# Early square-root activation on ScalarE and reordered constant memsets on VectorE at the start of the first dense block

A Trainium2 kernel in raw Bass, reviewed for correctness before it was run.

## The reference

~~~python
import jax, jax.numpy as jnp
from jax import lax
import numpy as np
D_MODEL = 1024
BATCH = 1
SEQ = 1024
DEPTH = 2
MIX_WIDTH = D_MODEL
RWKV_WIDTH = MIX_WIDTH // 2
RWKV_HEAD = 64
RWKV_HEADS = RWKV_WIDTH // RWKV_HEAD
W_LORA = 64
A_LORA = 64
G_LORA = 128
LRU_WIDTH = MIX_WIDTH - RWKV_WIDTH
LRU_BLOCKS = 8
LRU_BLOCK = LRU_WIDTH // LRU_BLOCKS
LRU_CONV = 4
LRU_C = 8.0
S5_WIDTH = MIX_WIDTH
S5_GROUP = 16
S5_GROUPS = S5_WIDTH // S5_GROUP
S5_STATE = 64
D_FF = 2816
FFN_CONV = 3
NORM_EPS = 1e-6
GN_EPS = 64e-5
N_EVEN = (DEPTH + 1) // 2
N_ODD = DEPTH // 2
RWKV_SHIFT_COLS = 3 * RWKV_WIDTH + W_LORA + A_LORA + G_LORA
EVEN_IN_COLS = RWKV_SHIFT_COLS + 2 * LRU_WIDTH
kernel_name = "hybrid_rwkv7_rglru_s5_convffn"
def rms_norm(x, g):
    x32 = x.astype(jnp.float32)
    y = x32 * lax.rsqrt(jnp.mean(x32 * x32, axis=-1, keepdims=True) + NORM_EPS)
    return (y * g.astype(jnp.float32)).astype(x.dtype)
def causal_dwconv(x, w, b):
    k, c = w.shape
    y = lax.conv_general_dilated(x, w[:, None, :].astype(x.dtype), window_strides=(1,),
                                 padding=[(k - 1, 0)], dimension_numbers=('NWC', 'WIO', 'NWC'),
                                 feature_group_count=c)
    return y + b.astype(y.dtype)
def token_shift(p):
    return jnp.pad(p, ((0, 0), (1, 0), (0, 0)))[:, :-1]
def _lin_op(e1, e2):
    a1, b1 = e1
    a2, b2 = e2
    return a1 * a2, a2 * b1 + b2
def _cplx_op(e1, e2):
    a1r, a1i, b1r, b1i = e1
    a2r, a2i, b2r, b2i = e2
    return (a1r * a2r - a1i * a2i, a1r * a2i + a1i * a2r,
            a2r * b1r - a2i * b1i + b2r, a2r * b1i + a2i * b1r + b2i)
def wkv7(r, w, k, v, z, b):
    bn, s, h, n = r.shape
    def step(state, inp):
        r_t, w_t, k_t, v_t, z_t, b_t = inp
        sa = jnp.einsum('bhvk,bhk->bhv', state, z_t)
        state = (state * w_t[:, :, None, :] + sa[..., None] * b_t[:, :, None, :]
                 + v_t[..., None] * k_t[:, :, None, :])
        return state, jnp.einsum('bhvk,bhk->bhv', state, r_t)
    xs = tuple(jnp.swapaxes(t.astype(jnp.float32), 0, 1) for t in (r, w, k, v, z, b))
    state0 = jnp.zeros((bn, h, n, n), jnp.float32)
    _, ys = lax.scan(step, state0, xs)
    return jnp.swapaxes(ys, 0, 1)
def even_mixer(xn, w_in, mu, w0, w2, a0, a2, g2, k_k, k_a, r_k, ln_w, ln_b,
               conv_w, conv_b, gate_a_w, gate_a_b, gate_x_w, gate_x_b, lru_lambda, w_out):
    bn, s, _ = xn.shape
    f32 = jnp.float32
    rw = RWKV_WIDTH
    p = (xn @ w_in).astype(f32)
    pa = p[..., :RWKV_SHIFT_COLS]
    pa = pa + mu.astype(f32) * (token_shift(pa) - pa)
    r, k, v, wd, ad, gd = jnp.split(pa, [rw, 2 * rw, 3 * rw, 3 * rw + W_LORA, 3 * rw + W_LORA + A_LORA], axis=-1)
    w_log = -jax.nn.softplus(-(w0.astype(f32) + jnp.tanh(wd) @ w2.astype(f32))) - 0.5
    decay = jnp.exp(-jnp.exp(w_log))
    a = jax.nn.sigmoid(a0.astype(f32) + ad @ a2.astype(f32))
    g = jax.nn.sigmoid(gd) @ g2.astype(f32)
    hs = lambda t: t.reshape(bn, s, RWKV_HEADS, RWKV_HEAD)
    kk = hs(k * k_k.astype(f32))
    kk = kk / jnp.maximum(jnp.sqrt(jnp.sum(kk * kk, axis=-1, keepdims=True)), 1e-12)
    k = k * (1.0 + (a - 1.0) * k_a.astype(f32))
    y = wkv7(hs(r), hs(decay), hs(k), hs(v), -kk, kk * hs(a))
    mean = jnp.mean(y, axis=-1, keepdims=True)
    var = jnp.mean(jnp.square(y - mean), axis=-1, keepdims=True)
    y = ((y - mean) * lax.rsqrt(var + GN_EPS)).reshape(bn, s, rw) * ln_w.astype(f32) + ln_b.astype(f32)
    bonus = jnp.sum(hs(r) * hs(k) * r_k.astype(f32), axis=-1, keepdims=True) * hs(v)
    y_a = (y + bonus.reshape(bn, s, rw)) * g
    bx = p[..., RWKV_SHIFT_COLS:RWKV_SHIFT_COLS + LRU_WIDTH]
    bg = p[..., RWKV_SHIFT_COLS + LRU_WIDTH:]
    xc = causal_dwconv(bx, conv_w.astype(f32), conv_b.astype(f32))
    xb = xc.reshape(bn, s, LRU_BLOCKS, LRU_BLOCK)
    gr = jax.nn.sigmoid(jnp.einsum('bshi,hij->bshj', xb, gate_a_w.astype(f32)).reshape(bn, s, LRU_WIDTH) + gate_a_b.astype(f32))
    gi = jax.nn.sigmoid(jnp.einsum('bshi,hij->bshj', xb, gate_x_w.astype(f32)).reshape(bn, s, LRU_WIDTH) + gate_x_b.astype(f32))
    log_a = -LRU_C * gr * jax.nn.softplus(-lru_lambda.astype(f32))
    a_t = jnp.exp(log_a)
    u = xc * gi * jnp.sqrt(-jnp.expm1(2.0 * log_a))
    _, h = lax.associative_scan(_lin_op, (a_t, u), axis=1)
    y_b = h * jax.nn.gelu(bg)
    y_cat = jnp.concatenate([y_a, y_b], axis=-1).astype(xn.dtype)
    return y_cat @ w_out
def odd_mixer(xn, w_in, A_re, A_im, log_dt, B_re, B_im, C_re, C_im, D, w_glu):
    bn, s, _ = xn.shape
    f32 = jnp.float32
    u = (xn @ w_in).astype(f32)
    ug = u.reshape(bn, s, S5_GROUPS, S5_GROUP)
    lam_re = jnp.minimum(A_re.astype(f32), -1e-4)
    lam_im = A_im.astype(f32)
    dt = jnp.exp(log_dt.astype(f32))[:, None]
    mag = jnp.exp(lam_re * dt)
    ab_re = mag * jnp.cos(lam_im * dt)
    ab_im = mag * jnp.sin(lam_im * dt)
    den = lam_re * lam_re + lam_im * lam_im
    zr = ab_re - 1.0
    q_re = (zr * lam_re + ab_im * lam_im) / den
    q_im = (ab_im * lam_re - zr * lam_im) / den
    b_re = B_re.astype(f32)
    b_im = B_im.astype(f32)
    bb_re = q_re[..., None] * b_re - q_im[..., None] * b_im
    bb_im = q_re[..., None] * b_im + q_im[..., None] * b_re
    bu_re = jnp.einsum('bsgc,gnc->bsgn', ug, bb_re)
    bu_im = jnp.einsum('bsgc,gnc->bsgn', ug, bb_im)
    a_re = jnp.broadcast_to(ab_re[None, None], (1, s, S5_GROUPS, S5_STATE))
    a_im = jnp.broadcast_to(ab_im[None, None], (1, s, S5_GROUPS, S5_STATE))
    _, _, st_re, st_im = lax.associative_scan(_cplx_op, (a_re, a_im, bu_re, bu_im), axis=1)
    y = (jnp.einsum('gcn,bsgn->bsgc', C_re.astype(f32), st_re)
         - jnp.einsum('gcn,bsgn->bsgc', C_im.astype(f32), st_im)).reshape(bn, s, S5_WIDTH)
    y = jax.nn.gelu(y + D.astype(f32) * u).astype(xn.dtype)
    val, gate = jnp.split(y @ w_glu, 2, axis=-1)
    return val * jax.nn.sigmoid(gate)
def conv_ffn(xn, w_up, conv_w, conv_b, w_down):
    h = causal_dwconv(xn @ w_up, conv_w, conv_b)
    gate, val = jnp.split(h, 2, axis=-1)
    return (jax.nn.silu(gate) * val) @ w_down
def setup_inputs(seed: int = 0) -> dict:
    key = jax.random.key(seed)
    ks = iter(jax.random.split(key, 64))
    f32 = jnp.float32
    nrm = lambda shape, scale: jax.random.normal(next(ks), shape, f32) * scale
    uni = lambda shape, lo, hi: jax.random.uniform(next(ks), shape, f32, lo, hi)
    rw = RWKV_WIDTH
    inp = {}
    inp['x'] = nrm((BATCH, SEQ, D_MODEL), 1.0)
    inp['e_norm_g'] = 1.0 + nrm((N_EVEN, D_MODEL), 0.02)
    inp['e_w_in'] = nrm((N_EVEN, D_MODEL, EVEN_IN_COLS), D_MODEL ** -0.5)
    inp['e_mu'] = uni((N_EVEN, RWKV_SHIFT_COLS), 0.0, 1.0)
    inp['e_w0'] = uni((N_EVEN, rw), -6.0, -1.0)
    inp['e_w2'] = nrm((N_EVEN, W_LORA, rw), 0.1 * W_LORA ** -0.5)
    inp['e_a0'] = nrm((N_EVEN, rw), 0.1)
    inp['e_a2'] = nrm((N_EVEN, A_LORA, rw), 0.1 * A_LORA ** -0.5)
    inp['e_g2'] = nrm((N_EVEN, G_LORA, rw), G_LORA ** -0.5)
    inp['e_k_k'] = 0.85 + nrm((N_EVEN, rw), 0.02)
    inp['e_k_a'] = 1.0 + nrm((N_EVEN, rw), 0.02)
    inp['e_r_k'] = nrm((N_EVEN, RWKV_HEADS, RWKV_HEAD), 0.1)
    inp['e_ln_w'] = 1.0 + nrm((N_EVEN, rw), 0.02)
    inp['e_ln_b'] = nrm((N_EVEN, rw), 0.02)
    inp['e_conv_w'] = nrm((N_EVEN, LRU_CONV, LRU_WIDTH), LRU_CONV ** -0.5)
    inp['e_conv_b'] = nrm((N_EVEN, LRU_WIDTH), 0.02)
    inp['e_gate_a_w'] = nrm((N_EVEN, LRU_BLOCKS, LRU_BLOCK, LRU_BLOCK), LRU_BLOCK ** -0.5)
    inp['e_gate_a_b'] = nrm((N_EVEN, LRU_WIDTH), 0.02)
    inp['e_gate_x_w'] = nrm((N_EVEN, LRU_BLOCKS, LRU_BLOCK, LRU_BLOCK), LRU_BLOCK ** -0.5)
    inp['e_gate_x_b'] = nrm((N_EVEN, LRU_WIDTH), 0.02)
    a_c = uni((N_EVEN, LRU_WIDTH), 0.9, 0.999)
    a_base = a_c ** (1.0 / LRU_C)
    inp['e_lru_lambda'] = jnp.log(a_base) - jnp.log1p(-a_base)
    inp['e_w_out'] = nrm((N_EVEN, MIX_WIDTH, D_MODEL), MIX_WIDTH ** -0.5)
    n_idx = jnp.arange(S5_STATE, dtype=f32)
    inp['o_norm_g'] = 1.0 + nrm((N_ODD, D_MODEL), 0.02)
    inp['o_w_in'] = nrm((N_ODD, D_MODEL, S5_WIDTH), D_MODEL ** -0.5)
    inp['o_A_re'] = -0.5 + nrm((N_ODD, S5_GROUPS, S5_STATE), 0.01)
    inp['o_A_im'] = jnp.pi * n_idx + nrm((N_ODD, S5_GROUPS, S5_STATE), 0.01)
    inp['o_log_dt'] = uni((N_ODD, S5_GROUPS), float(np.log(1e-3)), float(np.log(1e-1)))
    inp['o_B_re'] = nrm((N_ODD, S5_GROUPS, S5_STATE, S5_GROUP), (2 * S5_GROUP) ** -0.5)
    inp['o_B_im'] = nrm((N_ODD, S5_GROUPS, S5_STATE, S5_GROUP), (2 * S5_GROUP) ** -0.5)
    inp['o_C_re'] = nrm((N_ODD, S5_GROUPS, S5_GROUP, S5_STATE), S5_STATE ** -0.5)
    inp['o_C_im'] = nrm((N_ODD, S5_GROUPS, S5_GROUP, S5_STATE), S5_STATE ** -0.5)
    inp['o_D'] = nrm((N_ODD, S5_WIDTH), 1.0)
    inp['o_w_glu'] = nrm((N_ODD, S5_WIDTH, 2 * D_MODEL), S5_WIDTH ** -0.5)
    inp['f_norm_g'] = 1.0 + nrm((DEPTH, D_MODEL), 0.02)
    inp['f_w_up'] = nrm((DEPTH, D_MODEL, 2 * D_FF), D_MODEL ** -0.5)
    inp['f_conv_w'] = nrm((DEPTH, FFN_CONV, 2 * D_FF), FFN_CONV ** -0.5)
    inp['f_conv_b'] = nrm((DEPTH, 2 * D_FF), 0.02)
    inp['f_w_down'] = nrm((DEPTH, D_FF, D_MODEL), D_FF ** -0.5)
    inp['final_norm_g'] = 1.0 + nrm((D_MODEL,), 0.02)
    return inp
def reference(x, e_norm_g, e_w_in, e_mu, e_w0, e_w2, e_a0, e_a2, e_g2, e_k_k, e_k_a, e_r_k,
              e_ln_w, e_ln_b, e_conv_w, e_conv_b, e_gate_a_w, e_gate_a_b, e_gate_x_w, e_gate_x_b,
              e_lru_lambda, e_w_out, o_norm_g, o_w_in, o_A_re, o_A_im, o_log_dt, o_B_re, o_B_im,
              o_C_re, o_C_im, o_D, o_w_glu, f_norm_g, f_w_up, f_conv_w, f_conv_b, f_w_down,
              final_norm_g):
    for i in range(DEPTH):
        j = i // 2
        if i % 2 == 0:
            x = x + even_mixer(rms_norm(x, e_norm_g[j]), e_w_in[j], e_mu[j], e_w0[j], e_w2[j],
                               e_a0[j], e_a2[j], e_g2[j], e_k_k[j], e_k_a[j], e_r_k[j],
                               e_ln_w[j], e_ln_b[j], e_conv_w[j], e_conv_b[j],
                               e_gate_a_w[j], e_gate_a_b[j], e_gate_x_w[j], e_gate_x_b[j],
                               e_lru_lambda[j], e_w_out[j])
        else:
            x = x + odd_mixer(rms_norm(x, o_norm_g[j]), o_w_in[j], o_A_re[j], o_A_im[j],
                              o_log_dt[j], o_B_re[j], o_B_im[j], o_C_re[j], o_C_im[j],
                              o_D[j], o_w_glu[j])
        x = x + conv_ffn(rms_norm(x, f_norm_g[i]), f_w_up[i], f_conv_w[i], f_conv_b[i], f_w_down[i])
    return rms_norm(x, final_norm_g)
_drawn_inputs = setup_inputs
def setup_inputs(seed=0):
    import zlib
    import numpy as np
    out = dict(_drawn_inputs(seed))
    spreads = {}
    factors = {'e_norm_g': 2.889,
     'e_w2': 23.197,
     'e_a0': 3.09,
     'e_a2': 3.301,
     'e_k_k': 56.16,
     'e_k_a': 6.126,
     'e_ln_w': 53.008,
     'e_ln_b': 51.639,
     'e_gate_a_b': 44.881,
     'e_gate_x_b': 33.765,
     'o_norm_g': 50.02,
     'o_A_re': 64.0,
     'o_B_re': 3.168,
     'o_B_im': 3.1,
     'o_C_re': 3.139,
     'o_C_im': 3.131,
     'f_norm_g': 8.491,
     'f_conv_b': 8.352,
     'final_norm_g': 8.251,
     'e_conv_b': 3.41}
    for name, (base, spread) in spreads.items():
        noise = np.random.default_rng([zlib.crc32(name.encode()), seed]).standard_normal(out[name].shape)
        drawn = base * np.exp(spread * noise) if base else spread * noise
        out[name] = __import__('jax').numpy.asarray(drawn.astype(out[name].dtype))
    for name, factor in factors.items():
        out[name] = (out[name] * factor).astype(out[name].dtype)
    return out
~~~

## The kernel before

This version passed the check below.

Parts that the change does not touch are left out, as marked.

~~~python
import math
from contextlib import ExitStack
import concourse.bass as bass
from concourse import mybir
F32 = mybir.dt.float32
F32R = mybir.dt.float32r
ALU = mybir.AluOpType
ACT = mybir.ActivationFunctionType
P = 128
D_MODEL = 1024
SEQ = 1024
HALF = 512
DT = D_MODEL // P
RW = 512
RT = RW // P
HEAD = 64
HEADS = RW // HEAD
D_FF = 2816
FT = D_FF // P
FGROUP = FT // 2
NORM_EPS = 1e-6
GN_EPS = 64e-5
LRU_C = 8.0
EXP_MINUS_HALF = 0.6065306597126334
CH = 128
NCH = SEQ // CH
# ... lines 27 to 33 left out
COL = {}
# ... lines 35 to 41 left out
PCOLS = COL["f_conv_b"] + 2 * 2 * FT
# ... lines 43 to 45 left out
def trunk(nc, io, out):
    ctx = ExitStack()
    sems = {}
    def sem(name):
        if name not in sems:
            sems[name] = ctx.enter_context(nc.semaphore(name))
        return sems[name]
    def sb(scope, name, shape, dt=F32):
        return scope.enter_context(nc.sbuf_tensor(name, shape, dt))
    def ps(scope, name, shape):
        return scope.enter_context(nc.psum_tensor(name, shape, F32))
# ... lines 57 to 91 left out
    ones_row = sb(ctx, "ones_row", [SEQ // P, P])
    norm_eps = sb(ctx, "norm_eps", [P, 1])
    def col(name, k=0):
        return prm[:, COL[name] + k:COL[name] + k + 1]
# ... lines 96 to 99 left out
    TB = SEQ // P
# ... lines 101 to 107 left out
    KC = 4
# ... lines 109 to 165 left out
    EV = 22
    CONV0, GATE0 = 14, 18
    LRU_TILES = EV - CONV0
    p_even = sb(proj, "p_even", [P, EV, SEQ])
    P_EVEN_AT = nc.sbuf_base - 4 * EV * SEQ
    LEVELS = 7
    level_mask = sb(proj, "level_mask", [P, LEVELS, P])
    causal = sb(proj, "causal", [P, 2, P])
    TOP_AT = P_EVEN_AT + 4 * 43968
# ... lines 175 to 183 left out
    names = ("decay", "logsum", "grow", "a", "kk", "ksq", "k2", "rk")
    flat_temps = p_even[:, 18:22, :].rearrange("p c t -> p (c t)")
    T = {n: flat_temps[:, HALF * k:HALF * (k + 1)].rearrange("p (i t) -> p i t", i=RT)
         for k, n in enumerate(names)}
    y_sq = T["ksq"]
    y_last, norm_last = T["grow"], T["a"]
    B_TOK, K_TOK, V_TOK = 0, 1, 2
    EYE = 6 * RT + 1
    SUM_SCALE = 65536.0
# ... lines 193 to 209 left out
    def tokens(first, n, c):
        return p_even[:, first:first + n, bass.ds(c * CH, CH)]
    def tt(out_, a, b, op):
        return nc.vector.tensor_tensor(out_, a, b, op)
# ... lines 214 to 297 left out
    X_AT, XT_AT, MX_AT = ([1 + (2 * k + g) * RT for g in range(2)] for k in range(3))
# ... lines 299 to 391 left out
    def codes_act(act, c):
        wait(act, "lora", c, 3, back=1)
        up(nc.scalar.activation(lora_x[0:HEAD, :], p_even[0:HEAD, 12, bass.ds(c * CH, CH)], ACT.Tanh), "lora_in")
        up(nc.scalar.activation(lora_x[HEAD:P, :], p_even[HEAD:P, 12, bass.ds(c * CH, CH)], ACT.Copy), "lora_in")
        up(nc.scalar.activation(sig_g[:, :], p_even[:, 13, bass.ds(c * CH, CH)], ACT.Sigmoid), "lora_in")
    def sigmoids_act(act, c):
        wait(act, "biased", c, 1)
# ... lines 399 to 769 left out
    with ExitStack() as sc:
# ... lines 771 to 774 left out
        dn = Dense(sc, "e")
        x_stage = p_even[:, 6:14, :]
        xn = p_even[:, 14:22, :].rearrange("p b (c t) -> p b c t", t=P)
        rows = p_even[:, 3, 0:4 * P].rearrange("p (k c) -> p k c", c=P)
        gain_row = p_even[0:DT, 3, 4 * P:5 * P]
        gain = sb(sc, "x_gain", [P, DT])
        held_hi, held_lo = (nc.alloc_sbuf_tensor_at(f"held_{n}", [P, 2, KC, P], F32R, offset=P_EVEN_AT + 4 * SEQ * k)
                            for k, n in enumerate(("hi", "lo")))
        held_raw = p_even[:, 2, :].rearrange("p (s k n) -> p s k n", s=2, k=KC)
        x_sq = sb(sc, "x_sq", [P, TB])
        x_rstd = sb(sc, "x_rstd", [P, TB])
        x_diag = p_even[:, 4, 0:2 * P].rearrange("p (s t) -> p s t", s=2)
        x_ones = p_even[:, 4, 2 * P:3 * P]
        x_root_wide = p_even[:, 4, 3 * P:5 * P].rearrange("p (s t) -> p s t", s=2)
        def x_ps(b, h):
            return dn.acc[h][:, HALF:SEQ] if b % 2 else g_psum[0][:, h * HALF:(h + 1) * HALF]
# ... lines 791 to 794 left out
        IN_FLIGHT = 4
        x_loaded = [sem(f"x_loaded{s}") for s in range(IN_FLIGHT)]
        rows_loaded, pool_consts = sem("rows_loaded"), sem("pool_consts")
        x_consts = sem("norm_consts")
        x_turned, x_kept, x_root, x_inv, x_spread, x_scaled, x_hi, x_lo = (
            sem(n) for n in "x_turned x_kept x_root x_inv x_spread x_scaled x_hi x_lo".split())
# ... lines 801 to 808 left out
        poly = sb(sc, "lam_poly", [P, 4])
        same_block = p_even[:, 4, :].rearrange("p (k c) -> p k c", c=P)
        gw = p_even[:, 5, :].rearrange("p (g c j) -> p g c j", g=2, c=4)
        g_r, g_i, a_t, th = (p_even[:, 6 + 2 * k:8 + 2 * k, :] for k in range(4))
        lam_exp, decay_ready = sem("lam_exp"), sem("decay_ready")
        masks_done = sem("masks_done")
# ... lines 815 to 823 left out
        with nc.Block() as block:
# ... lines 825 to 906 left out
                                                    pattern=[[1 << k, P >> k], [0, 1 << k]], channel_multiplier=-1))
                def causal_masks():
                    link.run(pool.memset(causal[:, :, :], 1.0))
                    for k in range(2):
                        link.run(pool.affine_select(out=causal[:, k, :], in_=causal[:, k, :], compare_op=ALU.is_ge, fill=0.0,
                                                    base=k - 1, pattern=[[1, P]], channel_multiplier=-1))
                for n in range(2, EV):
                    dn.take_lo(pool, DT, n, 0)
                    if n == 2:
                        link.run(pool.memset(same_block[:, :, :], 1.0))
                    if 2 <= n < 5:
                        block_masks(3 * (n - 2), min(3 * (n - 1), LEVELS))
                    if n == 5:
                        causal_masks()
                        link.close()
                    if n == 18:
                        pool.wait_ge(unit_free, 2 + 18)
                        raw_pool(pool, 0)
                        centre_pool(pool, 0)
                    if n == 20:
                        rk_pool(pool, 0)
                        first_keys_pool(pool)
            @block.tensor
            def _(pe):
                def gates_pe(c):
                    pe.wait_ge(unit_free, 2 + c + 1)
                    pe.wait_ge(rows_loaded, 16 * (1 + n_prm + 4))
                    if c:
                        pe.wait_ge(l_sig, 2 * c)
                    for g in range(2):
                        for h in range(2):
                            last = nc.tensor.matmul(g_psum[g][:, h * HALF:(h + 1) * HALF], gw[:, g, c, :],
                                                    p_even[:, CONV0 + c, h * HALF:(h + 1) * HALF], start=True, stop=True)
                    last.then_inc(l_gates, 1)
                dense_credit_pe(pe)
                start(pe, "pe")
                def turn_x(b):
                    pe.wait_ge(x_loaded[b % IN_FLIGHT], 16 * (b // IN_FLIGHT + 1))
                    if b >= 2:
                        pe.wait_ge(x_kept, 2 * (b - 1))
                        pe.wait_ge(x_scaled, 3 * (b - 1))
                    for c in range(DT):
                        last = nc.tensor.transpose(x_ps(b, c // KC)[:, (c % KC) * P:(c % KC + 1) * P],
                                                   x_stage[:, b, c * P:(c + 1) * P], ident[:, :])
                        if c % KC == KC - 1:
                            last.then_inc(x_turned, 1)
                def spread_x(b):
                    pe.wait_ge(x_inv, 2 * b + 4)
                    nc.tensor.matmul(spread_ps(b), x_ones, x_diag[:, b % 2, :], start=True, stop=True).then_inc(x_spread, 1)
                def half_product(n, h, s):
                    w_hi, w_lo = (held_hi, held_lo) if n else (dn.hi, dn.lo)
                    pe.wait_ge(x_lo, TB * (h + 1))
                    pe.wait_ge(w_lo_done, 2 * n + s + 3)
                    if h == 0 and s == 0:
                        pe.wait_ge(unit_free, n + 1)
                    for j in range(KC):
                        for w, x in ((w_hi, xn_hi), (w_hi, xn_lo), (w_lo, xn_hi)):
                            first = s == 0 and j == 0 and w is w_hi and x is xn_hi
                            final = s == 1 and j == KC - 1 and w is w_lo
                            last = nc.tensor.matmul(dn.acc[n][:, h * HALF:(h + 1) * HALF], w[:, s, j, :],
                                                    x[:, KC * s + j, h * HALF:(h + 1) * HALF], start=first, stop=final)
                    if h:
                        last.then_inc(w_used, 1)
                pe.wait_ge(x_consts, 4)
                pe.wait_ge(pool_consts, 4)
                pe.wait_ge(rows_loaded, 16)
                nc.tensor.transpose(ident_ps, ident[:, :], ident[:, :])
                nc.tensor.transpose(dn.acc[0][:, 0:DT], gain_row, ident[0:DT, 0:DT]).then_inc(x_turned, 1)
                for b in range(TB):
                    if b >= TB - 2:
                        half_product(0, 0, b - (TB - 2))
                    turn_x(b)
                    spread_x(b)
                half_product(1, 0, 0)
                half_product(1, 0, 1)
                pe.wait_ge(rows_loaded, 16 * (1 + n_prm))
                pe.wait_ge(x_scaled, 3 * TB)
                pe.wait_ge(x_kept, 2 * TB)
                for k in range(4):
                    last = nc.tensor.transpose(turned_prm[:, k, :], rows[:, k, :], ident[:, :])
                last.then_inc(x_turned, 1)
                for n in range(2):
                    for s in range(2):
                        half_product(n, 1, s)
                for n in range(1, EV):
                    if n > 1:
                        dn.product(pe, DT, xn_hi, xn_lo, n, n % 2, n, 0)
                    if n in (1, 2):
                        gates_pe(n - 1)
                    if n in (7, 8):
                        gates_pe(n - 5)
                    if n == 15:
                        pe.wait_ge(l_sig, 8)
                        lora_codes_pe(pe, 0)
                    if n == 16:
                        lora_gate_pe(pe, 0)
                    if n == 18:
                        k_sum_pe(pe, 0)
                    if n == 20:
                        bonus_pe(pe, 0)
            @block.scalar
            def _(act):
                def start_unit(u, tile, slot):
                    act.wait_ge(w_used, u * 2 + 4)
                    nc.scalar.activation(p_even[:, bass.ds(tile, 1), :], dn.acc[slot][:, :], ACT.Identity,
                                         scale=start_scale[:, bass.ds(tile, 1)],
                                         bias=start_bias[:, bass.ds(tile, 1)]).then_inc(started, 1)
                def lru_sigmoids_act(c):
                    s = c % 2
                    act.wait_ge(l_gates, c + 1)
                    if c >= 2:
                        act.wait_ge(l_out, c - 1)
                    nc.scalar.activation(g_r[:, s, :], g_psum[0][:, :], ACT.Sigmoid,
                                         bias=col("e_gate_a_b", c)).then_inc(l_sig, 1)
                    nc.scalar.activation(g_i[:, s, :], g_psum[1][:, :], ACT.Sigmoid,
                                         bias=col("e_gate_x_b", c)).then_inc(l_sig, 1)
                def tanh_act(c):
                    act.wait_ge(decay_ready, 1)
                    act.wait_ge(l_sig, 2 * c + 1)
                    nc.scalar.activation(th[:, c % 2, :], g_r[:, c % 2, :], ACT.Tanh,
                                         scale=decay_c[:, c:c + 1]).then_inc(l_tanh, 1)
                def lru_exps_act(p):
                    for c in (2 * p, 2 * p + 1):
                        act.wait_ge(l_arg, c + 1)
                        nc.scalar.activation(a_t[:, c % 2, :], a_t[:, c % 2, :], ACT.Exp).then_inc(l_exp, 1)
                def lru_roots_act(p):
                    for c in (2 * p, 2 * p + 1):
                        act.wait_ge(l_kept, c + 1)
                        nc.scalar.activation(th[:, c % 2, :], th[:, c % 2, :], ACT.Sqrt).then_inc(l_root, 1)
                def gelus_act(p):
                    for c in (2 * p, 2 * p + 1):
                        act.wait_ge(started, 4 + c + 1)
                        nc.scalar.activation(p_even[:, GATE0 + c, :], p_even[:, GATE0 + c, :],
                                             ACT.Gelu_apprx_tanh).then_inc(l_gelu, 1)
                def xn_hi_act(b):
                    for h in range(2):
                        act.wait_ge(x_scaled, 3 * b + h + 2)
                        nc.scalar.copy(xn_hi[:, KC * h:KC * h + KC, b * P:(b + 1) * P],
                                       xn[:, b, KC * h:KC * h + KC, :]).then_inc(x_hi, 1)
                act.wait_ge(x_consts, 1)
                def x_root_act(b):
                    act.wait_ge(x_loaded[b % IN_FLIGHT], 16 * (b // IN_FLIGHT + 1))
                    nc.scalar.activation(p_even[:, 14 + b, :], x_stage[:, b, :], ACT.Square, accum_out=x_sq[:, b:b + 1]).then_inc(x_root, 1)
                    act.wait_ge(x_root, 2 * b + 1)
                    nc.scalar.activation(x_rstd[:, b:b + 1], x_sq[:, b:b + 1], ACT.Sqrt, scale=1.0 / D_MODEL,
                                         bias=norm_eps[:, 0:1]).then_inc(x_root, 1)
                x_root_act(0)
                for b in range(TB):
                    if b + 1 < TB:
                        x_root_act(b + 1)
                    act.wait_ge(x_turned, 2 * b + 3)
                    nc.scalar.copy(x_res[:, KC:DT, b * P:(b + 1) * P],
                                   x_ps(b, 1).rearrange("p (c t) -> p c t", t=P)).then_inc(x_kept, 1)
                    act.wait_ge(x_spread, b + 1)
                    if b >= 2:
                        act.wait_ge(x_scaled, 3 * (b - 1))
                    nc.scalar.copy(x_root_wide[:, b % 2, :], spread_ps(b)).then_inc(x_kept, 1)
                    if b:
                        xn_hi_act(b - 1)
                    if b == 3:
                        dn.take_hi(act, DT, 0, 0)
                    if b in (4, 5):
                        act.wait_ge(w_loaded[b - 4], 32)
                        nc.scalar.copy(held_hi[:, b - 4, :, :], held_raw[:, b - 4, :, :]).then_inc(w_hi_done, 1)
                xn_hi_act(TB - 1)
                act.wait_ge(x_turned, 2 * TB + 2)
                nc.scalar.copy(prm[:, :].rearrange("p (k c) -> p k c", c=P), turned_prm).then_inc(x_hi, 1)
                act.wait_ge(tables, 8)
                nc.scalar.activation(lam_abs[:, :], lam_abs[:, :], ACT.Exp, scale=-1.0).then_inc(lam_exp, 1)
                for n in range(1, EV):
                    if n > 1:
                        dn.take_hi(act, DT, n, 0, 0, 1, 2 if n == 2 else 0)
                    if n in (3, 4):
                        lru_sigmoids_act(n - 3)
                    if n in (5, 11):
                        lru_exps_act(n // 6)
                    if n in (6, 12):
                        lru_roots_act(n // 6 - 1)
                    if n in (7, 13):
                        gelus_act(n // 13)
                    if n in (9, 10):
                        lru_sigmoids_act(n - 7)
                    if n > 1:
                        dn.take_hi(act, DT, n, 0, 1, 2, 2 if n == 2 else 0)
                    tile = tile_of_unit(n - 1)
                    if tile == 4:
                        act.wait_ge(masks_done, 1)
                    if tile == 5:
                        act.wait_ge(l_gates, 4)
                    if tile == 12:
                        act.wait_ge(l_out, 4)
                    start_unit(n - 1, tile, (n - 1) % 2)
                    if n in (3, 4):
                        tanh_act(n - 3)
                    if n in (9, 10):
                        tanh_act(n - 7)
                    if n == 14:
                        start(act, "act")
                        act.wait_ge(r_consts, 2)
                    if n == 15:
                        act.wait_ge(unit_free, 2 + 14)
                        codes_act(act, 0)
                    if n == 16:
                        sigmoids_act(act, 0)
                    if n == 18:
                        square_act(act, 0)
                    if n == 19:
                        logs_act(act, 0, 0, 1)
                        roots_act(act, 0, 0, 1)
                        gate_act(act, 0)
                        exps_act(act, 0, 0, 0)
                        exps_act(act, 0, 0, 1)
                    if n == 21:
                        first_bonus_act(act)
            @block.vector
            def _(dve):
                nc.vector.memset(gw[:, :, :, :], 0.0).then_inc(tables, 1)
                nc.vector.memset(norm_eps[:, :], NORM_EPS).then_inc(x_consts, 1)
                nc.vector.memset(pick[:, :], 0.0).then_inc(sem("norm_consts"), 1)
                nc.vector.memset(ones_row[:, :], 1.0).then_inc(sem("norm_consts"), 1)
                dve.wait_ge(sem("norm_consts"), 3)
                nc.vector.memset(pick[:, DT - 1:DT], 1.0).then_inc(sem("norm_consts"), 1)
                dense_credit_dve(dve)
                def x_inv_dve(b):
                    dve.wait_ge(x_root, 2 * b + 2)
                    nc.vector.reciprocal(x_rstd[:, b:b + 1], x_rstd[:, b:b + 1]).then_inc(x_inv, 1)
                    dve.wait_ge(x_inv, 2 * b + 3)
                    if b >= 2:
                        dve.wait_ge(x_spread, b - 1)
                    nc.vector.tensor_scalar(x_diag[:, b % 2, :], ident_ps, x_rstd[:, b:b + 1], None,
                                            ALU.mult).then_inc(x_inv, 1)
                dve.wait_ge(pool_consts, 4)
                nc.vector.memset(x_ones, 1.0).then_inc(x_inv, 1)
                for b in range(TB):
                    if b == 0:
                        dve.wait_ge(x_turned, 1)
                        nc.vector.tensor_copy(gain[:, :], dn.acc[0][:, 0:DT]).then_inc(x_inv, 1)
                        x_inv_dve(0)
                    if b + 1 < TB:
                        x_inv_dve(b + 1)
                    dve.wait_ge(x_turned, 2 * b + 2)
                    nc.vector.tensor_copy(x_res[:, 0:KC, b * P:(b + 1) * P],
                                          x_ps(b, 0).rearrange("p (c t) -> p c t", t=P)).then_inc(x_scaled, 1)
                    dve.wait_ge(x_kept, 2 * b + 2)
                    for c in range(DT):
                        if c == KC:
                            dve.wait_ge(x_turned, 2 * b + 3)
                        ins = nc.vector.scalar_tensor_tensor(out=xn[:, b, c, :], in0=x_ps(b, c // KC)[:, (c % KC) * P:(c % KC + 1) * P],
                                                             scalar=gain[:, c:c + 1], in1=x_root_wide[:, b % 2, :],
                                                             op0=ALU.mult, op1=ALU.mult)
                        if c % KC == KC - 1:
                            ins.then_inc(x_scaled, 1)
                dve.wait_ge(x_hi, 2 * TB + 1)
                lam = prm[:, COL["e_lru_lambda"]:COL["e_lru_lambda"] + 4]
                nc.vector.scalar_tensor_tensor(out=lam_abs[:, :], in0=lam, scalar=-1.0, in1=lam, op0=ALU.mult,
                                               op1=ALU.max).then_inc(tables, 1)
                nc.vector.tensor_scalar(start_scale[:, 0:14], prm[:, COL["e_mu"]:COL["e_mu"] + 14],
                                        -1.0, 1.0, ALU.mult, ALU.add).then_inc(tables, 1)
                nc.vector.tensor_copy(start_scale[:, 14:18],
                                      prm[:, COL["e_conv_w"] + 12:COL["e_conv_w"] + 16]).then_inc(tables, 1)
                nc.vector.memset(start_scale[:, 18:22], 1.0).then_inc(tables, 1)
                nc.vector.memset(start_bias[:, 0:14], 0.0).then_inc(tables, 1)
                nc.vector.tensor_copy(start_bias[:, 14:18],
                                      prm[:, COL["e_conv_b"]:COL["e_conv_b"] + 4]).then_inc(tables, 1)
                nc.vector.memset(start_bias[:, 18:22], 0.0).then_inc(tables, 1)
                def decay_dve():
                    dve.wait_ge(lam_exp, 1)
                    link = Link(dve, "masks_dve")
                    link.run(nc.vector.tensor_scalar(den[:, :], lam_abs[:, :], 2.0, None, ALU.add))
                    link.run(nc.vector.reciprocal(den[:, :], den[:, :]))
                    link.run(nc.vector.tensor_tensor(z[:, :], lam_abs[:, :], den[:, :], ALU.mult))
                    link.run(nc.vector.tensor_tensor(z2[:, :], z[:, :], z[:, :], ALU.mult))
                    link.run(nc.vector.memset(poly[:, :], 1.0 / 17))
                    for k in range(15, 0, -2):
                        link.run(nc.vector.tensor_tensor(poly[:, :], poly[:, :], z2[:, :], ALU.mult))
                        link.run(nc.vector.tensor_scalar(poly[:, :], poly[:, :], 1.0 / k, None, ALU.add))
                    link.run(nc.vector.tensor_tensor(poly[:, :], poly[:, :], z[:, :], ALU.mult))
                    link.run(nc.vector.tensor_scalar(poly[:, :], poly[:, :], 2 * LRU_C, None, ALU.mult))
                    link.run(nc.vector.tensor_scalar(den[:, :], lam, -LRU_C, 0.0, ALU.mult, ALU.max))
                    nc.vector.tensor_tensor(decay_c[:, :], poly[:, :], den[:, :], ALU.add).then_inc(decay_ready, 1)
                    link.close()
                def masks_dve():
                    dve.wait_ge(sem("masks_pool"), 1 + 2 * LEVELS + 3)
                    link = Link(dve, "masks_dve")
                    link.run(nc.vector.tensor_copy(head_ones[:, :], same_block[:, 6, :]))
                    for k in range(LEVELS):
                        link.run(nc.vector.tensor_tensor(level_mask[:, k, :], same_block[:, k + 1, :], same_block[:, k, :],
                                                         ALU.subtract))
                    below = same_block[:, 0, :]
                    link.run(nc.vector.tensor_scalar(below, causal[:, 1, :], -1.0, 1.0, ALU.mult, ALU.add))
                    for k in range(LEVELS):
                        link.run(nc.vector.tensor_tensor(level_mask[:, k, :], level_mask[:, k, :],
                                                         below if k else causal[:, 0, :], ALU.mult))
                    link.run(nc.vector.tensor_tensor(level_mask[:, 1:LEVELS, :], level_mask[:, 1:LEVELS, :],
                                                     ident[:, :].unsqueeze(1).to_broadcast([P, LEVELS - 1, P]), ALU.add))
                    nc.vector.scalar_tensor_tensor(out=centre[:, :], in0=head_ones[:, :], scalar=-1.0 / HEAD,
                                                   in1=ident[:, :], op0=ALU.mult, op1=ALU.add).then_inc(masks_done, 1)
                    link.close()
                def tap(tile, slot, scale, back):
                    here = p_even[:, bass.ds(tile, 1), back:SEQ]
                    return nc.vector.scalar_tensor_tensor(out=here, in0=dn.acc[slot][:, 0:SEQ - back],
                                                          scalar=scale, in1=here, op0=ALU.mult, op1=ALU.add)
                def gated_dve(c):
                    s = c % 2
                    dve.wait_ge(decay_ready, 1)
                    dve.wait_ge(l_sig, 2 * c + 2)
                    nc.vector.tensor_scalar(a_t[:, s, :], g_r[:, s, :], decay_c[:, c:c + 1], -1.0,
                                            ALU.mult, ALU.mult).then_inc(l_arg, 1)
                    lru.did(nc.vector.tensor_tensor(g_i[:, s, :], g_i[:, s, :], p_even[:, CONV0 + c, :], ALU.mult))
                def kept_dve(c):
                    s = c % 2
                    dve.wait_ge(l_exp, c + 1)
                    dve.wait_ge(l_tanh, c + 1)
                    lru.run(nc.vector.tensor_tensor(g_r[:, s, :], a_t[:, s, :], a_t[:, s, :], ALU.mult))
                    nc.vector.scalar_tensor_tensor(out=th[:, s, :], in0=g_r[:, s, :], scalar=1.0, in1=th[:, s, :],
                                                   op0=ALU.add, op1=ALU.mult).then_inc(l_kept, 1)
                def scan_dve(c):
                    s = c % 2
                    dve.wait_ge(l_root, c + 1)
                    lru.run(nc.vector.tensor_tensor(g_i[:, s, :], g_i[:, s, :], th[:, s, :], ALU.mult))
                    lru.did(nc.vector.tensor_tensor_scan(g_r[:, s, :], a_t[:, s, :], g_i[:, s, :], 0.0, ALU.mult, ALU.add))
                def out_dve(c):
                    lru.wait()
                    dve.wait_ge(l_gelu, c + 1)
                    nc.vector.tensor_tensor(p_even[:, CONV0 + c, :], g_r[:, c % 2, :], p_even[:, GATE0 + c, :],
                                            ALU.mult).then_inc(l_out, 1)
                decay_dve()
                lru = Link(dve, "lru_dve")
                for n in range(EV):
                    tile = tile_of_unit(n)
                    if n in (6, 12):
                        for s in range(2):
                            out_dve(2 * (n // 6 - 1) + s)
                    if n < EV - 1:
                        dve.wait_ge(started, n + 1)
                    if tile >= GATE0:
                        if tile == GATE0:
                            dve.wait_ge(unit_free, 2 + 4)
                        dve.sem_inc(unit_free, 1)
                    elif tile >= CONV0:
                        for back in (1, 2, 3):
                            ins = tap(tile, n % 2, col("e_conv_w", tile - CONV0 + 4 * (3 - back)), back)
                            if back < 3:
                                ins.then_inc(spent, 1)
                                dve.wait_ge(spent, 2 * n + back)
                        ins.then_inc(unit_free, 1)
                    elif n < EV - 1:
                        tap(tile, n % 2, col("e_mu", tile), 1).then_inc(unit_free, 1)
                    if n in (2, 3):
                        gated_dve(n - 2)
                    if n in (8, 9):
                        gated_dve(n - 6)
                    if n in (4, 10):
                        for s in range(2):
                            kept_dve(2 * (n // 6) + s)
                    if n in (5, 11):
                        for s in range(2):
                            scan_dve(2 * (n // 6) + s)
# ... lines 1265 to 1282 left out
    with ExitStack() as sc:
# ... lines 1284 to 1321 left out
        CLEARED = ("x_loaded0 x_loaded1 x_loaded2 x_loaded3 rows_loaded pool_consts x_turned x_kept x_root x_inv x_spread x_scaled "
                   "x_hi x_lo e_tables e_spent l_gates l_sig l_tanh l_exp l_arg l_root l_gelu l_out l_kept").split()
        RENEWED = ("q_sum q_hi q_lo q_used q_snap q_evac q_conv q_raw_11 q_raw_12 q_raw_21 q_raw_22 "
# ... lines 1325 to 1327 left out
        with nc.Block() as block:
# ... lines 1329 to 1338 left out
            def _(act):
                nc.scalar.activation(p_even[:, last_tile, :], dn.acc[1][:, :], ACT.Identity,
                                     scale=start_scale[:, last_tile:last_tile + 1],
                                     bias=start_bias[:, last_tile:last_tile + 1]).then_inc(started, 1)
# ... lines 1343 to 1345 left out
            def _(dve):
# ... lines 1347 to 1352 left out
                dve.wait_ge(started, EV)
                here = p_even[:, last_tile, 1:SEQ]
                nc.vector.scalar_tensor_tensor(out=here, in0=dn.acc[1][:, 0:SEQ - 1], scalar=col("e_mu", last_tile),
                                               in1=here, op0=ALU.mult, op1=ALU.add).then_inc(unit_free, 1)
# ... lines 1357 to 1372 left out
    TILE = 4 * SEQ
    A_AT = P_EVEN_AT
    B_AT = A_AT + 16 * TILE
    C_AT = B_AT + 6 * TILE
    D_AT = C_AT + 16 * TILE
    E_AT = D_AT + 3 * TILE
# ... lines 1379 to 1382 left out
    SMALL_AT = E_AT + 2432 + 4 * P
# ... lines 1384 to 1406 left out
    class LateNorm:
# ... lines 1408 to 1445 left out
        def root_act(self, act):
            act.wait_ge(ln_summed, self.late + 1)
            nc.scalar.activation(rstd_rows[:, :], self.sums[:, :], ACT.Sqrt, scale=1.0 / D_MODEL,
                                 bias=norm_eps[0:TB, 0:1]).then_inc(n_root, 1)
        def rows_dve(self, dve):
            dve.wait_ge(n_root, self.n + 1)
# ... lines 1452 to 1467 left out
    class OutNorm(LateNorm):
# ... lines 1469 to 1474 left out
        def tile_act(self, act, c):
# ... lines 1476 to 1483 left out
            if c == 5:
                nc.scalar.activation(self.rstd[:, 1, 0:1], norm_eps[:, 0:1], ACT.Sqrt)
        def tile_dve(self, dve, c):
            if c == DT - 1:
# ... lines 1488 to 1525 left out
        def end_act(self, act, bank):
            act.wait_ge(ln_summed, self.late + 1)
            nc.scalar.activation(self.rstd[:, 0, :], bank[:, 0:TB], ACT.Sqrt, scale=1.0 / D_MODEL,
                                 bias=norm_eps[:, 0:1]).then_inc(n_root, 1)
            act.wait_ge(o_kept, DT - 1)
            act.wait_ge(n_inv, self.n + 1)
# ... lines 1532 to 1558 left out
    NP = FT
    SEVEN = 7
    ORDER = (0, 2, 1, 6, 3, 4, 5)
    POS = {k: p for p, k in enumerate(ORDER)}
    BLOCK = ("b11", "t2", "t1", "b21", "t3", "b22", "t4")
    BLOCKS = tuple(BLOCK[k] for k in ORDER)
# ... lines 1565 to 1572 left out
    d_hidden = nc.dram_tensor("hidden", (FT, P, SEQ), F32).ap()
    class Ffn:
        SCALE = [(0, "b11"), (0, "b12"), (0, "b21"), (0, "b22"), (1, "b11"), (1, "b12"), (1, "b21"), (1, "b22"),
                 (2, "b11"), (2, "b12"), (2, "b22"), (2, "b21"), (3, "b11"), (3, "b12"), (3, "b22"), (3, "b21")]
        SUM = [(0, "t1"), (0, "t2"), (0, "t3"), (0, "t4"), (1, "t1"), (1, "t2"), (1, "t3"), (1, "t4"),
               (2, "t1"), (2, "t2"), (2, "t4"), (2, "t3"), (3, "t1"), (3, "t2"), (3, "t4"), (3, "t3")]
        CAST = [(0, "low"), (0, "high"), (1, "low"), (1, "high"), (2, "low"), (2, "high"), (3, "b11"),
                (3, "t1"), (3, "t2"), (3, "t4"), (3, "b21"), (3, "t3"), (3, "b22")]
        REST = [(0, "low"), (0, "high"), (1, "low"), (1, "high"), (2, "low"), (3, "b11"), (2, "b21"),
                (3, "t1"), (3, "t2"), (3, "t4"), (3, "b21"), (2, "top"), (3, "t3"), (3, "b22")]
        SNAP = ("p1", "u2", "p5", "u3")
        EVAC = ("u2", "c22", "c21", "val", "c12", "gate")
# ... lines 1585 to 2266 left out
    Y_DVE = (0, 2, 3)
    Y_ACT = DT - len(Y_DVE)
    y_hi_done, y_hi_dve, y_lo_dve = sem("y_hi_done"), sem("y_hi_dve"), sem("y_lo_dve")
    K9 = L5 + 1
    HALVES = S5_PAIRS // 2
    d_states = nc.dram_tensor("s5_states", (DT, P, 4, 2 * L5 * 32), F32).ap()
    d_inputs = nc.dram_tensor("s5_inputs", (DT, P, 4, 4 * P), F32).ap()
    d_filters = nc.dram_tensor("s5_filters", (DT, P, 4, 2 * P), F32).ap()
    X_AT, Z_AT = C_AT + 5 * TILE, C_AT + 13 * TILE
    Q_AT = B_AT + 3 * TILE
# ... lines 2277 to 2306 left out
    V = {n: small[:, k, :] for k, n in enumerate(
        "lre dt lr ang turns mag s2 h c2 cos sin zr den qre qim t1 t2 ck sk aim".split())}
    TWO_PI = 6.283185307179586
# ... lines 2310 to 2312 left out
    ROUND = 12582912.0
    class Tables:
# ... lines 2315 to 2345 left out
        HALF_GROUPS = (1, 2)
# ... lines 2347 to 2671 left out
    W_AT = C_AT + 8 * TILE
# ... lines 2673 to 2685 left out
    with ExitStack() as sc:
# ... lines 2687 to 2725 left out
        PLACES = ((0, 0), (1, 0), (2, 0), (0, 1), (1, 1), (2, 1))
# ... lines 2727 to 2755 left out
        def y_part(dve, k):
            if k in Y_DVE:
                nc.vector.tensor_copy(c_hi[:, k, :], p_even[:, y_tiles[k], :]).then_inc(y_hi_dve, 1)
                dve.wait_ge(y_hi_dve, Y_DVE.index(k) + 1)
            else:
                dve.wait_ge(y_hi_done, 1 + sum(1 for j in range(k) if j not in Y_DVE))
            nc.vector.tensor_tensor(c_lo[:, k, :], p_even[:, y_tiles[k], :], c_hi[:, k, :].bitcast(F32),
                                    ALU.subtract).then_inc(y_lo_dve, 1)
        def y_hi_act(act, k):
            nc.scalar.copy(c_hi[:, k, :], p_even[:, y_tiles[k], :]).then_inc(y_hi_done, 1)
        y_centre_ps, y_sum_ps = bank_a[:, 0:HALF], bank_a[:, HALF:SEQ]
        def last_centre_pe(pe):
# ... lines 2768 to 2804 left out
        OUT_PLACES = ((0, 0), (1, 0), (0, 1), (1, 1))
# ... lines 2806 to 3244 left out
INPUTS = ["x", "e_norm_g", "e_w_in", "e_mu", "e_w0", "e_w2", "e_a0", "e_a2", "e_g2", "e_k_k", "e_k_a", "e_r_k",
# ... lines 3246 to 3249 left out
def kernel(**inputs):
# ... lines 3251 to 3255 left out
    io = {n: nc.dram_tensor(f"in_{n}", arrays[f"in_{n}"].shape, F32, kind="ExternalInput").ap() for n in INPUTS}
    out = nc.dram_tensor("out_0", (1, SEQ, D_MODEL), F32, kind="ExternalOutput").ap()
# ... lines 3258 to 3261 left out
~~~

## The change

The change takes the square root's activation-table load off the path of the first input norm. ScalarE issues a one-element `Sqrt` on `norm_eps` as soon as that constant is ready, before the first block of `x` arrives, and drops the result into a spare element of `p_even`. To release it sooner, VectorE fills `norm_eps` before it clears the large gate-weight tile `gw`. The later `Square` and `Sqrt` of `x_root_act` should then find their table already active.

~~~diff
--- before.py
+++ after.py
@@ -1043,8 +1043,9 @@
                         act.wait_ge(x_scaled, 3 * b + h + 2)
                         nc.scalar.copy(xn_hi[:, KC * h:KC * h + KC, b * P:(b + 1) * P],
                                        xn[:, b, KC * h:KC * h + KC, :]).then_inc(x_hi, 1)
                 act.wait_ge(x_consts, 1)
+                nc.scalar.activation(p_even[:, 5, 0:1], norm_eps[:, 0:1], ACT.Sqrt)
                 def x_root_act(b):
                     act.wait_ge(x_loaded[b % IN_FLIGHT], 16 * (b // IN_FLIGHT + 1))
                     nc.scalar.activation(p_even[:, 14 + b, :], x_stage[:, b, :], ACT.Square, accum_out=x_sq[:, b:b + 1]).then_inc(x_root, 1)
                     act.wait_ge(x_root, 2 * b + 1)
@@ -1119,10 +1120,10 @@
                     if n == 21:
                         first_bonus_act(act)
             @block.vector
             def _(dve):
+                nc.vector.memset(norm_eps[:, :], NORM_EPS).then_inc(x_consts, 1)
                 nc.vector.memset(gw[:, :, :, :], 0.0).then_inc(tables, 1)
-                nc.vector.memset(norm_eps[:, :], NORM_EPS).then_inc(x_consts, 1)
                 nc.vector.memset(pick[:, :], 0.0).then_inc(sem("norm_consts"), 1)
                 nc.vector.memset(ones_row[:, :], 1.0).then_inc(sem("norm_consts"), 1)
                 dve.wait_ge(sem("norm_consts"), 3)
                 nc.vector.memset(pick[:, DT - 1:DT], 1.0).then_inc(sem("norm_consts"), 1)
~~~

## The check

The check is the build for the chip, then a run in the instruction-level simulator with its race detector on. The run must end, and the outputs must be finite and agree with the reference within bounds. The ways it can end:

A. it passes
B. a data race: two accesses to the same memory (SBUF, PSUM or DRAM) that nothing orders, a PSUM bank conflict among them
C. a semaphore race: a wait that different increments can meet, or an increment or clear that is not ordered with a wait and can change what the wait sees
D. deadlock or hang: instructions wait on each other for ever, whether the build finds the cycle, the simulator stops, or the run times out
E. NaN or inf turns up in an output or on the way
F. wrong values: finite, but they differ from the reference by more than the check allows
G. a read of memory that was never written or still holds another tile's data, or an access out of bounds
H. the build refuses the kernel: no space, an operand or instruction that the hardware rules do not allow, or a check of the builder such as low-precision accumulation
I. the chip stops the program with an error

## The review, before the run

**Least trusted place: the destination of the new activation.** The added line writes `p_even[:, 5, 0:1]`. In the same scope, `gw = p_even[:, 5, :].rearrange("p (g c j) -> p g c j", g=2, c=4)` makes tile 5 the gate-weight buffer. The element written is therefore `gw[:, 0, 0, 0]` on all 128 partitions. It is not scratch.

Other writers and readers of those bytes:
- VectorE runs `nc.vector.memset(gw[:, :, :, :], 0.0).then_inc(tables, 1)` over all 2·4·128 = 1024 elements per partition, element 0 included.
- The gate-weight loads are in lines left out. `pe.wait_ge(rows_loaded, 16 * (1 + n_prm + 4))` ahead of the gate matmuls suggests four DMAs into it.
- PE reads `gw[:, g, c, :]` in `gates_pe`. For g = 0, c = 0 this includes the written column.

What orders the ScalarE write against the memset:
- ScalarE's only wait before it is `act.wait_ge(x_consts, 1)`. The lines above it in that block are all function definitions.
- `x_consts` is `sem("norm_consts")`. In the new VectorE order its first increment comes from `memset(norm_eps)`, now instruction 1. The `gw` memset is instruction 2 and increments `tables`, which ScalarE does not read until `act.wait_ge(tables, 8)`, far later.
- When the count reaches 1, the `gw` memset has not finished and may not have started. By the Trainium skill's VectorE page a memset takes one cycle per element, so 1024 elements at 0.96 GHz last about 1.07 µs. ScalarE is released at the start of that window.
- VectorE does not wait for ScalarE before the memset either. The two writes have no edge in either direction.

With the old order the same wait would have followed the `gw` memset in VectorE's queue. The two hunks together remove that protection. The write also lacks a visible edge against the gate DMAs: `rows_loaded` is not waited on by ScalarE, and this activation increments nothing.

Consequences by landing order: if the memset lands last, the element becomes 0 and nothing is lost. If ScalarE lands last, sqrt(1e-6) = 1e-3 stays in column 0 of the first gate block. Only elements a DMA later overwrites are repaired. If it lands after the DMA, a real weight is replaced. All outcomes are finite and small, so the race detector should speak before any value comparison.

Checked and found safe:
- `norm_eps` is written before the new read: count 1 now means exactly that memset.
- `norm_consts` still totals 4: `norm_eps`, `pick`, `ones_row`, then `pick`'s last column. `dve.wait_ge(sem("norm_consts"), 3)` and `pe.wait_ge(x_consts, 4)` still hold, and VectorE makes all four increments in order.
- `tables` still reaches 8: one from `gw` and seven from `lam_abs` on. Its first increment is still the `gw` memset, so a wait for 1 keeps its meaning.
- No semaphore was added and no wait can be starved, so there is no new deadlock.
- Operands are legal: [128, 1] fp32 in SBUF, aligned, with the same function and source form as the existing dummy `Sqrt` in `OutNorm.tile_act`.
- The discarded result needs no reader, and the input is written and finite. No PSUM bank is touched.
- The later `Sqrt` in `x_root_act` does not depend on the dummy numerically.
- `x_stage` (tiles 6–13), the squares (tiles 14–21), `held_hi`/`held_lo` (tiles 0–1), `held_raw` (2), `rows` (3) and `x_diag` (4) do not overlap tile 5. `gw` is the only collision seen.

Chances: A 4, B 91, C 1, D 1, E 0.5, F 1.5, G 0.5, H 0.5, I 0.
Forecast: B

## The result

The version failed with a data race.

~~~text
RaceCondition: Single-core race (core 0)
WRITE(p_even) without proper synchronization with prior op WRITE(p_even) which is DVE instruction #2, but this WRITE is only synchronized with DVE instructions through #1.
Prior Instruction I-2121 : DVE Memset out=[dt.float32@p_even_set+5120:[[22528, 128], [1, 1024]]] mode=Const constant=0  update:S[e_tables]++1
Current Instruction I-1745 : ACT Activation wait:S[norm_consts]>=1 out=[dt.float32@p_even_set+5120:[[22528, 128], [1, 1]]] in=[dt.float32@norm_eps_set:[[1, 128], [1, 1]], 0, 1, 0] func=ActivationFunctionType.Sqrt 
~~~

## The repair

A later version passed the same check. Against the failing version:

~~~diff
--- before.py
+++ after.py
@@ -1038,19 +1038,19 @@
                         act.wait_ge(started, 4 + c + 1)
                         nc.scalar.activation(p_even[:, GATE0 + c, :], p_even[:, GATE0 + c, :],
                                              ACT.Gelu_apprx_tanh).then_inc(l_gelu, 1)
                 def xn_hi_act(b):
                     for h in range(2):
                         act.wait_ge(x_scaled, 3 * b + h + 2)
                         nc.scalar.copy(xn_hi[:, KC * h:KC * h + KC, b * P:(b + 1) * P],
                                        xn[:, b, KC * h:KC * h + KC, :]).then_inc(x_hi, 1)
                 act.wait_ge(x_consts, 1)
-                nc.scalar.activation(p_even[:, 5, 0:1], norm_eps[:, 0:1], ACT.Sqrt)
+                nc.scalar.activation(p_even[:, 4, 7 * P:7 * P + 1], norm_eps[:, 0:1], ACT.Sqrt)
                 def x_root_act(b):
                     act.wait_ge(x_loaded[b % IN_FLIGHT], 16 * (b // IN_FLIGHT + 1))
                     nc.scalar.activation(p_even[:, 14 + b, :], x_stage[:, b, :], ACT.Square, accum_out=x_sq[:, b:b + 1]).then_inc(x_root, 1)
                     act.wait_ge(x_root, 2 * b + 1)
                     nc.scalar.activation(x_rstd[:, b:b + 1], x_sq[:, b:b + 1], ACT.Sqrt, scale=1.0 / D_MODEL,
                                          bias=norm_eps[:, 0:1]).then_inc(x_root, 1)
                 x_root_act(0)
                 for b in range(TB):
                     if b + 1 < TB:
~~~

## Why

**The fault.** The added line `nc.scalar.activation(p_even[:, 5, 0:1], norm_eps[:, 0:1], ACT.Sqrt)` discards its result into tile 5 of `p_even`. In the same scope tile 5 is the gate-weight buffer: `gw = p_even[:, 5, :].rearrange("p (g c j) -> p g c j", g=2, c=4)`. The dummy therefore writes `gw[:, 0, 0, 0]`, which VectorE also clears with `nc.vector.memset(gw[:, :, :, :], 0.0).then_inc(tables, 1)`.

The tool's operands agree. `p_even` has 22 tiles of 1024 elements, which is the partition step of 22528. The offset 5120 is 5 · 1024, the start of tile 5. The memset covers `[1, 1024]` from there and the activation `[1, 1]` from the same address.

**The order of events.** ScalarE's only wait ahead of the write in this block is `act.wait_ge(x_consts, 1)`, printed as `wait:S[norm_consts]>=1`. The second hunk made `memset(norm_eps)` VectorE's first instruction and the `gw` memset its second. A count of 1 now proves that instruction 1 has finished and nothing more.

The `gw` memset reports on another semaphore, `e_tables` in the message, which ScalarE has not waited on by then. VectorE does not wait for ScalarE either. Hence "DVE instruction #2, but this WRITE is only synchronized with DVE instructions through #1".

Each hunk supplies one half: the first adds a write into a tile in use, and the second moves the signal ahead of that tile's clearing.

**The repair.** One line changes. The destination becomes `p_even[:, 4, 7 * P:7 * P + 1]`, element 4 · 1024 + 896 = 4992, outside the 1024 elements that start at 5120. The dummy no longer touches `gw`, so no order against the memset, or against whatever loads `gw`, is needed. This removes the overlap itself, so it is a cure and not a silencing.

In tile 4 the early users that are printed stop short of that element: `x_diag` takes 0 to 255, `x_ones` 256 to 383 and `x_root_wide` 384 to 639. The later user is `same_block = p_even[:, 4, :].rearrange("p (k c) -> p k c", c=P)`, where the element is `same_block[:, 7, 0]`. GpSimd refills the whole tile with `pool.memset(same_block[:, :, :], 1.0)` at n = 2, after `dn.take_lo(pool, DT, n, 0)`. The leftover square root is therefore overwritten before the masks are built.

The reordered memsets stay in the repaired version. In either order the first increment of `norm_consts` is that of `memset(norm_eps)`, so reading `norm_eps` after a count of 1 is sound. The early `Sqrt` itself stays too.

**Not settled.** What orders the dummy before GpSimd's memset of `same_block` lies in lines left out; the passing check says that some edge exists. The run stopped at the first race, so it does not show whether the failing version also raced with the loads of the gate weights. Restoring the old memset order while keeping tile 5 would cover the clash with the memset, but not those loads by any printed line; not run. No timing is shown, so the gain from the early `Sqrt` is unproven.

## On a chip

It could do harm on a chip: the Trainium skill's architecture page says that the engines run in parallel and that unsynchronised access to the same memory is a real hazard. By the code, if ScalarE's write lands last, sqrt(1e-6) = 1e-3 stays in the first gate column wherever no later load replaces it, and if it lands after a load it replaces a weight. No run shown says which order would occur or whether the outputs would leave their bounds.

## The review in hindsight

The forecast was right, and for the reason the tool gave. Two steps decided it. The first was resolving the discarded result's address to a name: "The element written is therefore `gw[:, 0, 0, 0]` on all 128 partitions. It is not scratch." The second was numbering VectorE's queue in its new order: "`memset(norm_eps)`, now instruction 1. The `gw` memset is instruction 2". Together with the single `act.wait_ge(x_consts, 1)`, these are the numbers 1 and 2 in the message.

The review also looked at the gate loads as a second possible clash with the same write. The run neither confirms nor refutes that, because it stopped at the memset. The review's list of tile users, with tile 5 as the only collision, is consistent with the repair, which moves the write to tile 4 and changes nothing else. No real flaw stands out.

## What to carry to other kernels

A dummy instruction issued only to warm a table still writes its output; look up every view over the chosen destination before calling it scratch. When a signal is moved earlier in an engine's queue, list the instructions it has overtaken: a count that used to cover them may cover them no longer. Check each wait on that semaphore against the new order, comparing the bytes the waiter writes as well as those it reads.
